# A change to a kernel

A Trainium2 kernel in Tile for eight cores. Each change is traced through the code before it is run; then its result is given, and at the end why.

## The inputs

From the reference program:

~~~python
D_MODEL = 1024
BATCH = 1
SEQ = 512
DEPTH = 1
CHUNK = 64
Q_BLOCK = 128
D_A = D_MODEL // 2
N_A = 64
H_A = D_A // N_A
LORA_W = max(32, int(round(1.8 * D_A ** 0.5 / 32)) * 32)
LORA_A = max(32, int(round(1.8 * D_A ** 0.5 / 32)) * 32)
LORA_G = max(32, int(round(0.6 * D_A ** 0.8 / 32)) * 32)
LNX_EPS = 64e-5
D_B = D_MODEL // 2
HD_B = 64
H_B = D_B // HD_B
D_FF = ((8 * D_MODEL // 3 + 255) // 256) * 256
RMS_EPS = 1e-6
SHIFT_COLS = 3 * D_A + LORA_W + LORA_A + LORA_G
FOX_COLS = 3 * D_B + H_B
IN_COLS = SHIFT_COLS + FOX_COLS + 2 * D_MODEL
kernel_name = "rwkv7_fox_gated_macaron_block"
~~~

The reference program's inputs, by name, type and shape, before any split over the cores:

~~~text
x: bfloat16 [1, 512, 1024]
ffn1_norm: bfloat16 [1, 1024]
ffn1_w1: bfloat16 [1, 1024, 2816]
ffn1_w3: bfloat16 [1, 1024, 2816]
ffn1_w2: bfloat16 [1, 2816, 1024]
mix_norm: bfloat16 [1, 1024]
w_in: bfloat16 [1, 1024, 5288]
shift_mu: bfloat16 [1, 1696]
rwkv_w0: bfloat16 [1, 512]
rwkv_w_up: bfloat16 [1, 32, 512]
rwkv_a0: bfloat16 [1, 512]
rwkv_a_up: bfloat16 [1, 32, 512]
rwkv_g_up: bfloat16 [1, 96, 512]
rwkv_k_k: bfloat16 [1, 512]
rwkv_k_a: bfloat16 [1, 512]
rwkv_r_k: bfloat16 [1, 8, 64]
rwkv_lnx_g: bfloat16 [1, 512]
rwkv_lnx_b: bfloat16 [1, 512]
rwkv_proj: bfloat16 [1, 512, 1024]
fox_f_bias: bfloat16 [1, 8]
fox_q_norm: bfloat16 [1, 64]
fox_k_norm: bfloat16 [1, 64]
fox_proj: bfloat16 [1, 512, 1024]
w_out: bfloat16 [1, 1024, 1024]
ffn2_norm: bfloat16 [1, 1024]
ffn2_w1: bfloat16 [1, 1024, 2816]
ffn2_w3: bfloat16 [1, 1024, 2816]
ffn2_w2: bfloat16 [1, 2816, 1024]
final_norm: bfloat16 [1024]
~~~

## The kernel

This version passes the check below. Parts that the changes do not touch are left out, as marked.

~~~python
import numpy as np
import ml_dtypes
from contextlib import ExitStack
from concourse import bass, mybir
BF = mybir.dt.bfloat16
F32 = mybir.dt.float32
AF = mybir.ActivationFunctionType
OP = mybir.AluOpType
AX = mybir.AxisListType
GROUPS = [list(range(8))]
ALL = ("core_a", "core_b", "hbm")
RMS_EPS = 1e-6
LNX_EPS = 64e-5
DEC = float(np.exp(-0.5))
HS = [slice(0, 256), slice(256, 512)]
ORDER = """
proj_T2.0 norm_sum.0 norm_pow.0 proj_T1.0 norm_sum.1 norm_spread.0 norm_pow.1 proj_T1.1 norm_copy.0 u1.0 norm_spread.1
u2.0 s1a.0 hold proj_T2.1 norm_copy.1 s1b.0 s2a.0 u1.1 sqk.0 pz.0 s2b.0 s1a.1 pk.0 u2.1 tw.0 s1b.1 tha.0 pw.0 kin.0
sqk.1 pz.1 rn.0 tw.1 pk.1 pv.0 thw.0 asg.0 kin.1 tha.1 rspread.0 rn.1 scan.0 s2a.1 pw.1 vv.0 asg.1 kkn.0 rspread.1
thw.1 kmod.0 bt0.0 proj_T3.1 em.0 scan.1 inclf ep.0 kmod.1 PC.0 bt.0 ep.1 kq.0 kkn.1 PC.1 em.1 ar0.0 proj_T3.0 kq.1
bt0.1 ar0.1 s2b.1 rkp0.1 bt.1 pT.0 u3.1 pA.0 pT.1 rkp1.1 pA.1 ar1.0 proj_T0.0 s3a.1 aT0.0 D0.0 rkp0.0 ar1.1 pr.0 D1.0
pr.1 aT1.0 proj_T0.1 rkp1.0 D0.1 aT0.1 lz.10 pE.0 D1.1 proj_vf.1 E0.0 aT1.1 lZ.10 pE.1 lz.11 pv.1 u3.0 E0.1 ld.10 vv.1
# ... lines 23 to 32 left out
BUSY = (4, 4)
# ... lines 34 to 46 left out
def _dbg(nc, name, ap):
    pass
# ... lines 49 to 68 left out
def kernel(tc, ins, outs):
    nc = tc.nc
    V, S, G, T = nc.vector, nc.scalar, nc.gpsimd, nc.tensor
# ... lines 72 to 83 left out
    with ExitStack() as es:
        sb = es.enter_context(tc.tile_pool(name="sb", bufs=1))
        wk = es.enter_context(tc.tile_pool(name="wk", bufs=3))
        pa = es.enter_context(tc.tile_pool(name="pa", bufs=4, space=bass.MemoryType.PSUM))
        pb = es.enter_context(tc.tile_pool(name="pb", bufs=4, space=bass.MemoryType.PSUM))
        def PA(shape, dt=F32):
            return pa.tile(shape, dt, name="pa")
        def PB(shape, dt=F32):
            return pb.tile(shape, dt, name="pb")
        PC_ = PB
        def sbt(shape, dt, name, tag=None):
            return sb.tile(shape, dt, name=name, tag=tag) if tag else sb.tile(shape, dt, name=name)
        def load(o_, i_, eng=None):
            return (eng or nc.sync).dma_start(out=o_, in_=i_)
# ... lines 98 to 125 left out
        identf = sbt([128, 128], F32, "identf")
# ... lines 127 to 136 left out
        def level_operand(i):
            z = sbt([128, 4, 128], BF, f"Z{i}")
            V.memset(z[:], 0.0)
            odd = lambda t: t.rearrange("p (n two b) -> p n two b", two=2, b=2 << i)[:, :, 1, :]
            for c in range(4):
                V.tensor_copy(odd(z[:, c, :]), odd(ident[:]))
            Zt.append([z[:, 0:2, :], z[:, 2:4, :]])
        for i in range(2):
            level_operand(i)
        def w2_tiles(n):
            return sbt([128, 8, 2, 128], BF, n + "p", tag="w2p"), sbt([96, 8, 128], BF, n + "r", tag="w2r")
        def load_w2(ts, src):
            sr = src.rearrange("(r q) c -> r q c", q=352)
            load(ts[0][:].rearrange("p r j c -> p r (j c)"), sr[:, 0:256, :].rearrange("r (p j) c -> p r (j c)", j=2))
            load(ts[1][:], sr[:, 256:352, :].rearrange("r p c -> p r c"))
        win = ins["w_in"][0]
        wiT = {}
        def load_wi(name, pieces, gate=None):
            M = sum(n for n, _ in pieces)
            t = sbt([128, 8, M], BF, "wi_" + name, tag="wi_" + name)
            if gate:
                gate(t[0:1, 0, 0:1])
            at = 0
            for n, src in pieces:
                load(t[:, :, at:at + n], kp(win[:, src]))
                at += n
            wiT[name] = (t, M)
# ... lines 164 to 196 left out
        ET = mybir.EngineType
        order_ = {ET.PE, ET.DVE, ET.Activation}
        def rstd(ms, n, name, scale):
            t = wk.tile([128, 4], F32, name="rin")
            V.tensor_scalar(out=t[:, 0:n], in0=ms, scalar1=scale, scalar2=RMS_EPS, op0=OP.mult, op1=OP.add)
            r = sbt([128, n], F32, name)
            G.tensor_tensor(r[:], t[:, 0:n], nhalf[:, 0:n], op=OP.pow)
            return r
        def spread(ps, r, n, M=128):
            for c in range(n):
                T.matmul(ps[0:M, c * 128:(c + 1) * 128], lhsT=r[:, c:c + 1].broadcast_to([128, M]), rhs=identf[:], start=True, stop=True)
        hid = [sbt([128, 8, 512], BF, f"hid{m}") for m in range(2)] + [[sbt([96, 8, 256], BF, f"hid2{h}") for h in range(2)]]
        hid_list = [hid[0][:], hid[1][:], hid[2][0][:], hid[2][1][:]]
        BC = "R p f -> S p R f"
        hds = [sbt([128, 512], BF, f"hd{m}", tag=f"hd{m}") for m in range(3)]
        def cols_of(m):
            return slice(m, 256, 2) if m < 2 else slice(256, 352)
        def mm(ps, m, w, x_, ks):
            for k in ks:
                T.matmul(ps[0:96 if m == 2 else 128, :], lhsT=w[k // 4][:, k % 4, cols_of(m)], rhs=x_(k), start=(k == 0), stop=(k == 7))
        def fin(m, halves, rs, rsh):
            M = 96 if m == 2 else 128
            an = [wk.tile([128, 256], F32, name="an") for _ in halves]
            sl = [wk.tile([128, 256], BF, name="sl") for _ in halves]
# ... lines 221 to 229 left out
        def send(m, h):
            src = hds[2][0:96, HS[h]] if m == 2 else hds[m][:]
            dst = hid[2][h][:] if m == 2 else hid[m][:]
            sem = ccs[0].sems[m if m < 2 else 2 + h]
            inc = ccs[0].remote_dma_broadcast_einops(dst, src, remote_sem=sem, repeat=BC)
            ccs[0].wait_inc(sem, inc, acquire=[dst])
        ccs = [None]
        def share(h, px, xnew, gain, xall, cc, sem, tag):
            xb = sbt([128, 260], BF, f"xb{tag}{h}", tag=f"xb{h}")
            sq = wk.tile([128, 256], BF, name="sq")
            S.activation(sq[:], px, AF.Square)
            V.tensor_scalar(out=xb[:, 0:256], in0=px, scalar1=gain, scalar2=None, op0=OP.mult)
            ps = PB([128, 2])
            for j in range(2):
                T.matmul(ps[:, j:j + 1], lhsT=sq[:, j * 128:(j + 1) * 128], rhs=onesb[:, 0:1], start=True, stop=True)
            V.tensor_copy(xb[:, 256:258], ps[:])
            V.tensor_tensor(xb[:, 258:260], ps[:], xb[:, 256:258], op=OP.subtract)
            inc = cc.remote_dma_broadcast_einops(xall[h], xb[:], remote_sem=sem, repeat=BC)
            cc.wait_inc(sem, inc, acquire=[xall[h]])
            S.activation(xnew[:, HS[h]], px, AF.Copy)
        def busy(n):
            if n:
                ps = PB([128, 512])
                for i in range(n):
                    T.matmul(ps[:], lhsT=scratch[:, 0:128], rhs=scratch[:], start=True, stop=True)
        def total(xall, tag):
            st = wk.tile([128, 2], F32, name="st")
            V.tensor_reduce(out=st[:], in_=xall[:, :, 256:260].rearrange("p r (l c) -> p c r l", l=2), axis=AX.XY, op=OP.add)
            return rstd(st[:], 2, tag, 1.0 / 1024)
        def norm_half(rc, h, rs, rsh):
            pr = PB([128, 256])
            spread(pr, rc, 2)
            S.activation(rs[:, HS[h]], pr[:], AF.Copy)
            S.activation(rsh[:, HS[h]], pr[:], AF.Copy, scale=0.5)
        hT = sbt([128, 8, 512], BF, "hT", tag="zall")
        ss = sbt([128, 4, 2], F32, "ss")
        g1 = sbt([128, 8], F32, "g1")
        rs0 = sbt([128, 512], F32, "rs0", tag="lnq")
        rsh0 = sbt([128, 512], F32, "rsh0", tag="uT1")
        x1 = sbt([128, 512], F32, "x1")
        omu = sbt([128, 4], F32, "omu")
        misc = sbt([128, 8], F32, "misc")
        x1t = sbt([128, 2, 8, 260], BF, "xall1", tag="xall1")
        xall1 = [x1t[:, h] for h in range(2)]
        with tc.collective(replica_groups=GROUPS, shared_outs=hid_list + xall1, sems=6) as cc, tc.manual_schedule(engines=order_ | {ET.Pool}):
            ccs[0] = cc
            S.activation(silu_warm[:], silu_warm[:], AF.Silu)
            ptg = PB([128, 8], BF)
            T.transpose(ptg[:], g1b[:], ident[0:8, 0:8])
            V.tensor_copy(g1[:], ptg[:])
            def squares(i):
                junk = wk.tile([128, 1024], BF, name="junk", bufs=1)
                S.activation(junk[:, 0:512], xt[i][:, 0:512], AF.Square, accum_out=ss[:, i, 0:1])
                junk = wk.tile([128, 512], BF, name="junk2", bufs=1)
                V.scalar_tensor_tensor(out=junk[:], in0=xt[i][:, 512:], scalar=1.0, in1=xt[i][:, 512:],
                                       op0=OP.mult, op1=OP.mult, accum_out=ss[:, i, 1:2])
            squares(0)
            for i in range(4):
                pt, pu = PB([128, 5, 128], BF), PA([128, 3, 128], BF)
                for k in range(8):
                    T.transpose(pt[:, k, :] if k < 5 else pu[:, k - 5, :], xt[i][:, k * 128:(k + 1) * 128], ident[:])
                ts = slice(i * 128, i * 128 + 128)
                V.tensor_tensor(hT[:, 0:5, ts], pt[:], g1[:, 0:5].unsqueeze(2).broadcast_to([128, 5, 128]), op=OP.mult)
                for k in range(5, 8):
                    S.activation(hT[:, k, ts], pu[:, k - 5, :], AF.Copy, scale=g1[:, k:k + 1])
            for i in range(1, 4):
                squares(i)
            sst = wk.tile([128, 4], F32, name="sst")
            V.tensor_tensor(sst[:], ss[:, :, 0], ss[:, :, 1], op=OP.add)
            rt1 = rstd(sst[:], 4, "rt1", 1.0 / 1024)
            rhl = [sbt([128, 4], BF, f"rt1{q}") for q in range(2)]
            V.tensor_copy(rhl[0][:], rt1[:])
            V.tensor_tensor(rhl[1][:], rt1[:], rhl[0][:], op=OP.subtract)
            xh = [lambda k, h=h: hT[:, k, HS[h]] for h in range(2)]
            xw = lambda k: hT[:, k, :]
# ... lines 305 to 315 left out
            for c in range(4):
                for q, t in enumerate(rhl):
                    T.matmul(prs[:, c * 128:(c + 1) * 128], lhsT=t[:, c:c + 1].broadcast_to([128, 128]), rhs=ident[:], start=(q == 0), stop=(q == 1))
            S.activation(rs0[:], prs[:], AF.Copy)
            S.activation(rsh0[:], prs[:], AF.Copy, scale=0.5)
            mm(b1, 1, w3a, xw, range(4, 8))
            mm(a1, 1, w1a, xw, range(8))
# ... lines 323 to 331 left out
            V.tensor_copy(cols[:], colsb[:])
            V.tensor_scalar(out=omu[:], in0=cols[:, 0:4], scalar1=-1.0, scalar2=1.0, op0=OP.mult, op1=OP.add)
            for j, c, m_, a_ in ((0, 3, 0.5, 0.0), (1, 4, 0.5, 0.0), (2, 6, 0.5, 0.0), (3, 6, -0.5, 1.0), (4, 8, 0.125, 0.0)):
                V.tensor_scalar(out=misc[:, j:j + 1], in0=cols[:, c:c + 1], scalar1=m_, scalar2=a_, op0=OP.mult, op1=OP.add)
            S.activation(silu_warm[:], silu_warm[:], AF.Exp)
            for i in range(2, 6):
                level_operand(i)
            pd = [PA([128, 256]) for h in range(2)]
            def down(m, h, rows=range(8)):
                for r in rows:
                    if m < 2:
                        T.matmul(pd[h][:], lhsT=w2a[0][:, r, m, :], rhs=hid[m][:, r, HS[h]], start=(m + r == 0), stop=False)
                    else:
                        T.matmul(pd[h][:], lhsT=w2a[1][:, r, :], rhs=hid[2][h][:, r, :], start=False, stop=(r == 7))
            down(0, 0)
            down(0, 1)
            for i in range(4):
                T.matmul(pd[i // 2][:, (i % 2) * 128:(i % 2 + 1) * 128], lhsT=xc[:, i, :], rhs=ident[:], start=False, stop=False)
            down(1, 0)
            down(2, 0)
            down(1, 1, range(5))
            share(0, pd[0][:], x1, cols[:, 10:11], xall1, cc, cc.sems[4], "1")
            down(1, 1, range(5, 8))
            down(2, 1)
            share(1, pd[1][:], x1, cols[:, 10:11], xall1, cc, cc.sems[5], "1")
            busy(4)
        steps = {}
        def st(name):
            def add(f):
                assert name not in steps
                steps[name] = f
            return add
        P = {}
        rs1 = sbt([128, 512], F32, "rs1", tag="rs")
# ... lines 366 to 377 left out
        PC = sbt([64, 4], F32, "PC")
# ... lines 379 to 383 left out
        RH = sbt([128, 4, 128], BF, "RH")
        vv = sbt([128, 4, 128], BF, "vv")
        D = [sbt([128, 2, 128], BF, f"D{g}") for g in range(2)]
        E = [sbt([128, 2, 128], BF, f"E{g}") for g in range(2)]
# ... lines 388 to 390 left out
        Q = sbt([64, 4, 64], BF, "Q")
        rt = sbt([64, 4, 128], BF, "rt")
        X = sbt([64, 4, 64], BF, "X")
        ysend = sbt([128, 512], BF, "ysend")
        GG = sbt([128, 4, 64], BF, "GG")
        BB = sbt([128, 4, 64], BF, "BB")
# ... lines 397 to 410 left out
        C = lambda n: ct[:, offs[n][0]:offs[n][0] + offs[n][1]]
# ... lines 412 to 416 left out
        w1b, w3b = [[sbt([128, 4, 352], BF, f"{n}b{h}", tag=f"{n}a{h}") for h in range(2)] for n in ("w1", "w3")]
        w2b = w2_tiles("w2b")
        def hold(ap):
            V.memset(ap, 0.0)
        def late_loads():
# ... lines 422 to 435 left out
            for h in range(2):
                load(w1b[h][:], kp(ins["ffn2_w1"][0][h * 512:(h + 1) * 512, :]))
                load(w3b[h][:], kp(ins["ffn2_w3"][0][h * 512:(h + 1) * 512, :]))
            load_w2(w2b, ins["ffn2_w2"][0])
        @st("inclf")
        def _(): G.tensor_copy(inclf[:], C("incl"))
        def project(key, name, h):
            w, M = wiT[name]
            ps = P[key, h] = PA([128, 256])
            for k in range(8):
                T.matmul(ps[0:M, :], lhsT=w[:, k, :], rhs=xall1[h][:, k, 0:256], start=(k == 0), stop=(k == 7))
        def scaled(key, name, h):
            M = wiT[name][1]
            V.tensor_tensor(uT[name][0:M, HS[h]], P[key, h][0:M, :], rs1[0:M, HS[h]], op=OP.mult)
        def shift_a(u, s, M, c, h):
            S.activation(s[0:M, HS[h]], u[0:M, HS[h]], AF.Copy, scale=omu[0:M, c:c + 1])
        def shift_b(u, s, M, c, h):
            a = h * 256
            lo = max(a, 1)
            V.scalar_tensor_tensor(out=s[0:M, lo:a + 256], in0=u[0:M, lo - 1:a + 255], scalar=cols[0:M, c:c + 1],
                                   in1=s[0:M, lo:a + 256], op0=OP.mult, op1=OP.add)
        def half_steps(h):
            hs, cs2 = HS[h], slice(2 * h, 2 * h + 2)
            @st(f"proj_T1.{h}")
            def _(): project("T1", "T1", h)
            @st(f"norm_sum.{h}")
            def _():
                t, q = wk.tile([128, 2], F32, name="st"), wk.tile([128, 4], F32, name="rin")
                V.tensor_reduce(out=t[:], in_=xall1[h][:, :, 256:260].rearrange("p r (l c) -> p c r l", l=2), axis=AX.XY, op=OP.add)
                V.tensor_scalar(out=q[:, 0:2], in0=t[:], scalar1=1.0 / 1024, scalar2=RMS_EPS, op0=OP.mult, op1=OP.add)
                P["rin", h] = q
            @st(f"norm_pow.{h}")
            def _(): G.tensor_tensor(rc1[h][:], P["rin", h][:, 0:2], nhalf[:, 0:2], op=OP.pow)
            @st(f"norm_spread.{h}")
            def _():
                P["rs", h] = PB([128, 256])
                spread(P["rs", h], rc1[h], 2)
            @st(f"norm_copy.{h}")
            def _(): S.activation(rs1[:, hs], P["rs", h][:], AF.Copy)
            @st(f"u1.{h}")
            def _(): scaled("T1", "T1", h)
            if h == 0:
                @st("hold")
                def _(): late_loads()
            @st(f"s1a.{h}")
            def _(): shift_a(uT["T1"], s1, 128, 0, h)
            @st(f"s1b.{h}")
            def _(): shift_b(uT["T1"], s1, 128, 0, h)
            @st(f"tw.{h}")
            def _(): S.activation(tw[64:96, hs], s1[64:96, hs], AF.Tanh)
            @st(f"pw.{h}")
            def _():
                P["pw", h] = PB([64, 256])
                T.matmul(P["pw", h][:], lhsT=waup[64:96, :], rhs=tw[64:96, hs], start=True, stop=True)
            @st(f"thw.{h}")
            def _(): S.activation(thw[:, hs], P["pw", h][:], AF.Tanh, scale=0.5, bias=misc[0:64, 0:1])
            @st(f"scan.{h}")
            def _():
                for c in (2 * h, 2 * h + 1):
                    V.tensor_tensor_scan(out=cs[:, c, :], data0=onesf[0:64, :], data1=thw[:, c * 128:(c + 1) * 128],
                                         initial=0.0, op0=OP.add, op1=OP.add)
            @st(f"sqk.{h}")
            def _(): S.activation(sqk[:, hs], s1[0:64, hs], AF.Square, scale=cols[0:64, 5:6])
            @st(f"pk.{h}")
            def _():
                P["pk", h] = PB([128, 2])
                for i in range(2):
                    T.matmul(P["pk", h][:, i:i + 1], lhsT=sqk[:, (2 * h + i) * 128:(2 * h + i + 1) * 128], rhs=onesb[0:64, 0:1], start=True, stop=True)
            @st(f"kin.{h}")
            def _(): V.tensor_scalar(out=kin[:, cs2], in0=P["pk", h][:], scalar1=1e-24, scalar2=None, op0=OP.max)
            @st(f"rn.{h}")
            def _(): G.tensor_tensor(rn[:, cs2], kin[:, cs2], nhalf[:, 0:2], op=OP.pow)
            @st(f"pz.{h}")
            def _():
                P["pz", h] = PB([64, 256])
                T.matmul(P["pz", h][:], lhsT=waup[96:128, :], rhs=s1[96:128, hs], start=True, stop=True, tile_position=(96, 0))
            @st(f"tha.{h}")
            def _(): S.activation(tha[:, hs], P["pz", h][:], AF.Tanh, scale=0.5, bias=misc[0:64, 1:2])
            @st(f"asg.{h}")
            def _(): G.tensor_scalar(out=asg[:, hs], in0=tha[:, hs], scalar1=0.5, scalar2=0.5, op0=OP.mult, op1=OP.add)
            @st(f"rspread.{h}")
            def _():
                P["rn", h] = PB([64, 256])
                spread(P["rn", h], rn[:, cs2], 2, 64)
            @st(f"ep.{h}")
            def _(): S.activation(ep[:, cs2, 1:129], cs[:, cs2, :], AF.Exp, scale=-DEC / 2)
            @st(f"em.{h}")
            def _(): S.activation(em[:, cs2, :], cs[:, cs2, :], AF.Exp, scale=DEC / 2)
            @st(f"kkn.{h}")
            def _(): V.scalar_tensor_tensor(out=kkn[:, hs], in0=s1[0:64, hs], scalar=cols[0:64, 5:6], in1=P["rn", h][:], op0=OP.mult, op1=OP.mult)
            @st(f"ar0.{h}")
            def _(): V.tensor_tensor(ar[:, cs2, 0, :], c2(kkn, h), ep[:, cs2, 0:128], op=OP.mult)
            @st(f"bt0.{h}")
            def _(): V.tensor_tensor(bt0[:, hs], kkn[:, hs], asg[:, hs], op=OP.mult)
            @st(f"bt.{h}")
            def _(): V.tensor_tensor(bt[:, cs2, :], c2(bt0, h), em[:, cs2, :], op=OP.mult)
            @st(f"kmod.{h}")
            def _(): G.tensor_scalar(out=kmod[:, hs], in0=tha[:, hs], scalar1=misc[0:64, 2:3], scalar2=misc[0:64, 3:4], op0=OP.mult, op1=OP.add)
            @st(f"kq.{h}")
            def _(): G.tensor_tensor(kq[:, hs], s1[0:64, hs], kmod[:, hs], op=OP.mult)
            @st(f"PC.{h}")
            def _(): S.activation(PC[:, cs2], cs[:, cs2, 127], AF.Exp, scale=-DEC / 2)
        def ev(t, i):
            b = 1 << i
            return t.rearrange("p c (n two b) -> p c n two b", two=2, b=b)
        def pk_(t, i):
            return t.rearrange("p c (n b) -> p c n b", b=1 << i)
        def inverse_steps(g):
            g2 = slice(2 * g, 2 * g + 2)
            @st(f"pA.{g}")
            def _():
                P["pA", g] = PB([128, 2, 128])
                for j in range(2):
                    T.matmul(P["pA", g][:, j, :], lhsT=ar[:, 2 * g + j, 0, :], rhs=bt[:, 2 * g + j, :], start=True, stop=True)
            @st(f"D0.{g}")
            def _(): V.tensor_tensor(D[g][:], P["pA", g][:], bcm("dm0"), op=OP.mult)
            @st(f"D1.{g}")
            def _(): V.tensor_tensor(D[g][:], D[g][:], id2, op=OP.add)
            @st(f"pT.{g}")
            def _():
                P["pT", g] = PB([128, 2, 128])
                for j in range(2):
                    T.matmul(P["pT", g][:, j, :], lhsT=bt[:, 2 * g + j, :], rhs=ar[:, 2 * g + j, 0, :], start=True, stop=True)
            @st(f"aT0.{g}")
            def _(): V.tensor_tensor(aT[:, g2, 0:128], P["pT", g][:], bcm("strict"), op=OP.mult)
            @st(f"pE.{g}")
            def _():
                P["pE", g] = PB([128, 2, 128], BF)
                for j in range(2):
                    T.transpose(P["pE", g][:, j, :], D[g][:, j, :], ident[:])
            @st(f"E0.{g}")
            def _(): S.activation(E[g][:], P["pE", g][:], AF.Copy)
        def level_steps(i, g):
            Z = Zt[i - 1][g]
# ... lines 570 to 572 left out
            def _():
                bank = PB([128, 512])
                views["pz"] = pz = bank[:, 0:128].rearrange("p (c s) -> p c s", c=2)
                views["pd"] = bank[:, 128:256].rearrange("p (c s) -> p c s", c=2)
                for j in range(2):
                    T.matmul(pz[:, j, :], lhsT=aT[:, 2 * g + j, 0:128], rhs=Dv[:, j, :, 0, :], start=True, stop=True)
            @st(f"lZ.{i}{g}")
            def _():
                zm = C(f"z{i}").rearrange("p (n b) -> p n b", b=1 << i).unsqueeze(1).broadcast_to([128, 2, 64 >> i, 1 << i])
                V.tensor_tensor(Zv[:, :, :, 0, :], pk_(views["pz"], i), zm, op=OP.mult)
            if i < 6:
                @st(f"ld.{i}{g}")
                def _():
                    pd = views["pd"]
                    for j in range(2):
                        if g == 1:
                            T.matmul(pd[:, j, :], lhsT=ident[:], rhs=Dv[:, j, :, 0, :], start=True, stop=False)
                        T.matmul(pd[:, j, :], lhsT=E[g][:, j, :], rhs=Zv[:, j, :, 0, :], start=(g == 0), stop=True)
                @st(f"lD.{i}{g}")
                def _():
                    pdv = pk_(views["pd"], i)
                    if g == 0:
                        V.tensor_tensor(Dv[:, :, :, 0, :], Dv[:, :, :, 0, :], pdv, op=OP.add)
                    else:
                        S.activation(Dv[:, :, :, 0, :], pdv, AF.Copy)
            @st(f"le.{i}{g}")
            def _():
                views["pe"] = pe = PB([128, 2, 64])
                for j in range(2):
                    T.matmul(pe[:, j, :], lhsT=Z[:, j, :], rhs=Ev[:, j, :, 1, :], start=True, stop=True)
            @st(f"lE.{i}{g}")
            def _(): S.activation(Ev[:, :, :, 1, :], pk_(views["pe"][:], i), AF.Copy)
        def value_steps(h):
            hs, cs2 = HS[h], slice(2 * h, 2 * h + 2)
            @st(f"proj_T2.{h}")
            def _(): project("T2", "T2", h)
            @st(f"u2.{h}")
            def _(): scaled("T2", "T2", h)
            @st(f"s2a.{h}")
            def _(): shift_a(uT["T2"], s2, 128, 1, h)
            @st(f"s2b.{h}")
            def _(): shift_b(uT["T2"], s2, 128, 1, h)
            @st(f"kt.{h}")
            def _(): V.tensor_tensor(kt[:, cs2, :], c2(kq, h), em[:, cs2, :], op=OP.mult)
            @st(f"ar1.{h}")
            def _(): V.tensor_tensor(ar[:, cs2, 1, :], c2(s2, h), ep[:, cs2, 1:129], op=OP.mult)
            @st(f"rkp0.{h}")
            def _(): G.tensor_scalar(out=rkp[:, hs], in0=kq[:, hs], scalar1=cols[0:64, 7:8], scalar2=None, op0=OP.mult)
            @st(f"rkp1.{h}")
            def _(): G.tensor_tensor(rkp[:, hs], rkp[:, hs], s2[0:64, hs], op=OP.mult)
            @st(f"pm.{h}")
            def _():
                P["pm", h] = PB([128, 2, 256])
                for j in range(2):
                    c = 2 * h + j
                    T.matmul(P["pm", h][:, j, :], lhsT=kt[:, c, :], rhs=ar[:, c, :, :].rearrange("p a b -> p (a b)"), start=True, stop=True)
            @st(f"kT.{h}")
            def _(): V.tensor_tensor(kT[:, cs2, :], P["pm", h][:], bcm("amk"), op=OP.mult)
            @st(f"pv.{h}")
            def _():
                P["pv", h] = PB([128, 2, 128])
                for j in range(2):
                    c = 2 * h + j
                    T.matmul(P["pv", h][:, j, :], lhsT=s2[64:128, c * 128:(c + 1) * 128], rhs=C("ic")[64:128, :], start=True, stop=True)
            @st(f"vv.{h}")
            def _(): S.activation(vv[:, cs2, :], P["pv", h][:], AF.Copy)
            @st(f"pr.{h}")
            def _():
                P["pr", h] = PB([128, 2, 128])
                for j in range(2):
                    T.matmul(P["pr", h][:, j, :], lhsT=bt[:, 2 * h + j, :], rhs=ar[:, 2 * h + j, 1, :], start=True, stop=True)
            @st(f"aT1.{h}")
            def _(): V.tensor_tensor(aT[:, cs2, 128:256], P["pr", h][:], bcm("incl"), op=OP.mult)
            @st(f"ptk.{h}")
            def _():
                P["ptk", h] = ptk = PB([128, 2, 192], BF)
                for j in range(2):
                    c = 2 * h + j
                    T.transpose(ptk[:, j, 0:64], bt[:, c, :], ident[0:64, 0:64])
                    T.transpose(ptk[:, j, 64:128], kt[:, c, :], ident[0:64, 0:64])
                    T.transpose(ptk[:, j, 128:192], ar[:, c, 0, :], ident[0:64, 0:64])
            @st(f"tk.{h}")
            def _(): S.activation(aT[:, cs2, 256:320], P["ptk", h][:, :, 0:64], AF.Copy)
            @st(f"tk2.{h}")
            def _(): S.activation(tk[:, cs2, :], P["ptk", h][:, :, 64:128], AF.Copy)
            @st(f"RH0.{h}")
            def _(): S.activation(RH[:, cs2, 0:64], P["ptk", h][:, :, 128:192], AF.Copy, scale=-1.0)
            @st(f"pav.{h}")
            def _():
                P["pav", h] = PB([128, 2, 64])
                for j in range(2):
                    T.matmul(P["pav", h][:, j, :], lhsT=kT[:, 2 * h + j, 0:128], rhs=vv[:, 2 * h + j, 64:128], start=True, stop=True)
            @st(f"RH1.{h}")
            def _(): S.activation(RH[:, cs2, 64:128], P["pav", h][:], AF.Copy)
        def gate_steps(h):
            hs, cs2 = HS[h], slice(2 * h, 2 * h + 2)
            @st(f"proj_T3.{h}")
            def _(): project("T3", "T3", h)
            @st(f"u3.{h}")
            def _(): scaled("T3", "T3", h)
            @st(f"s3a.{h}")
            def _(): shift_a(uT["T3"], s3, 96, 2, h)
            @st(f"s3b.{h}")
            def _(): shift_b(uT["T3"], s3, 96, 2, h)
            @st(f"sg0.{h}")
            def _(): S.activation(sg[:, hs], s3[0:96, hs], AF.Tanh, scale=0.5)
            @st(f"sg1.{h}")
            def _(): G.tensor_scalar(out=sg[:, hs], in0=sg[:, hs], scalar1=0.5, scalar2=0.5, op0=OP.mult, op1=OP.add)
            @st(f"pg.{h}")
            def _():
                P["pg", h] = PB([128, 2, 66])
                for j in range(2):
                    c = 2 * h + j
                    T.matmul(P["pg", h][:, j, 0:64], lhsT=sg[:, c * 128:(c + 1) * 128], rhs=gup[:], start=True, stop=True)
                    T.matmul(P["pg", h][:, j, 64:65], lhsT=rkp[:, c * 128:(c + 1) * 128], rhs=onesb[0:64, 0:1], start=True, stop=True)
            @st(f"gt.{h}")
            def _():
                S.activation(gt[:, cs2, :], P["pg", h][:, :, 0:64], AF.Copy)
                S.activation(bon[:, cs2], P["pg", h][:, :, 64], AF.Copy)
            @st(f"GG.{h}")
            def _(): G.tensor_tensor(GG[:, cs2, :], gt[:, cs2, :], lnx[:, 0, :].unsqueeze(1).broadcast_to([128, 2, 64]), op=OP.mult)
            @st(f"BB0.{h}")
            def _():
                for c in (2 * h, 2 * h + 1):
                    V.scalar_tensor_tensor(out=BB[:, c, :], in0=vv[:, c, 0:64], scalar=bon[:, c:c + 1], in1=lnx[:, 1, :], op0=OP.mult, op1=OP.add)
            @st(f"BB1.{h}")
            def _(): G.tensor_tensor(BB[:, cs2, :], BB[:, cs2, :], gt[:, cs2, :], op=OP.mult)
        def summary_steps(g):
            g2 = slice(2 * g, 2 * g + 2)
            @st(f"pwu.{g}")
            def _():
                P["pwu", g] = PB([128, 2, 128])
                for j in range(2):
                    T.matmul(P["pwu", g][:, j, :], lhsT=E[g][:, j, :], rhs=RH[:, 2 * g + j, :], start=True, stop=True)
            @st(f"wu.{g}")
            def _(): V.tensor_copy(wu[:, g2, :], P["pwu", g][:])
            @st(f"pq.{g}")
            def _():
                P["pq", g] = pq = PB([64, 2, 192])
                for j in range(2):
                    c = 2 * g + j
                    T.matmul(pq[:, j, :], lhsT=wu[:, c, 0:64], rhs=aT[:, c, 128:320], start=True, stop=True)
            @st(f"Q.{g}")
            def _(): V.tensor_tensor(Q[:, g2, :], P["pq", g][:, :, 128:192], ident[0:64, 0:64].unsqueeze(1).broadcast_to([64, 2, 64]), op=OP.add)
            @st(f"rt.{g}")
            def _(): V.tensor_tensor(rt[:, g2, :], P["pq", g][:, :, 0:128], ar[:, g2, 1, :], op=OP.add)
        def state_steps(c):
            @st(f"px.{c}")
            def _():
                P["px", c] = px = PB([64, 64])
                T.matmul(px[:], lhsT=aT[:, c, 256:320], rhs=wu[:, c, 64:128], start=True, stop=False)
                T.matmul(px[:], lhsT=tk[:, c, :], rhs=vv[:, c, 64:128], start=False, stop=(c == 0))
                if c:
                    T.matmul(px[:], lhsT=Q[:, c, :], rhs=X[:, c, :], start=False, stop=True)
            @st(f"X.{c + 1}")
            def _(): V.tensor_scalar(out=X[:, c + 1, :], in0=P["px", c][:], scalar1=PC[:, c:c + 1], scalar2=None, op0=OP.mult)
        def out_steps(g):
            @st(f"py.{g}")
            def _():
                P["py", g] = py = PB([128, 2, 64])
                for j in range(2):
                    c = 2 * g + j
                    T.matmul(py[:, j, :], lhsT=aT[:, c, 128:256], rhs=wu[:, c, 64:128], start=True, stop=False)
                    T.matmul(py[:, j, :], lhsT=kT[:, c, 128:256], rhs=vv[:, c, 64:128], start=False, stop=(c == 0))
                    if c:
                        T.matmul(py[:, j, :], lhsT=rt[:, c, :], rhs=X[:, c, :], start=False, stop=True)
            @st(f"yj.{g}")
            def _():
                for j in range(2):
                    S.activation(yj[:, 2 * g + j, :], P["py", g][:, j, :], AF.Square, scale=0.125, accum_out=yst[:, g, j:j + 1])
            @st(f"yv.{g}")
            def _(): V.tensor_scalar(out=yst[:, g, 0:2], in0=yst[:, g, 0:2], scalar1=LNX_EPS, scalar2=None, op0=OP.add)
            @st(f"yr.{g}")
            def _(): G.tensor_tensor(yst[:, g, 2:4], yst[:, g, 0:2], nhalf[:, 0:2], op=OP.pow)
            @st(f"yn.{g}")
            def _():
                for j in range(2):
                    V.scalar_tensor_tensor(out=yn[:, 2 * g + j, :], in0=P["py", g][:, j, :], scalar=yst[:, g, 2 + j:3 + j], in1=GG[:, 2 * g + j, :],
                                           op0=OP.mult, op1=OP.mult)
            @st(f"yb.{g}")
            def _(): V.tensor_tensor(yn[:, 2 * g:2 * g + 2, :], yn[:, 2 * g:2 * g + 2, :], BB[:, 2 * g:2 * g + 2, :], op=OP.add)
            @st(f"pyt.{g}")
            def _():
                P["pyt", g] = PB([64, 2, 128], BF)
                for j in range(2):
                    T.transpose(P["pyt", g][:, j, :], yn[:, 2 * g + j, :], ident[:])
            @st(f"ysa.{g}")
            def _(): S.activation(ysend[0:64, HS[g]], P["pyt", g][:].rearrange("p a b -> p (a b)"), AF.Copy)
        def fox_half(h):
            h2 = slice(2 * h, 2 * h + 2)
            @st(f"proj_T0.{h}")
            def _(): project("T0", "T0", h)
            @st(f"u0.{h}")
            def _(): scaled("T0", "T0", h)
            @st(f"proj_vf.{h}")
            def _():
                P["vf", h] = PA([128, 2, 65])
                for i in range(2):
                    for k in range(8):
                        T.matmul(P["vf", h][:, i, :], lhsT=xall1[h][:, k, i * 128:(i + 1) * 128], rhs=wiT["vf"][0][:, k, :],
                                 start=(k == 0), stop=(k == 7))
            @st(f"vf.{h}")
            def _():
                V.tensor_tensor(fx[:, 0, h2], P["vf", h][:, :, 64], rc1[h][:], op=OP.mult)
                V.tensor_tensor(vf[:, h2, :], P["vf", h][:, :, 0:64], rc1[h][:].unsqueeze(2).broadcast_to([128, 2, 64]), op=OP.mult)
        def fox_steps():
            @st("lnexp")
            def _(): S.preload_act_table_set("natural_log_exp_and_others")
            @st("fx0")
            def _(): V.tensor_scalar(out=fx[:, 0, :], in0=fx[:, 0, :], scalar1=cols[:, 9:10], scalar2=None, op0=OP.add)
            @st("fx1")
            def _():
                S.activation(fx[:, 1, :], fx[:, 0, :], AF.Abs)
                S.activation(fx[:, 2, :], fx[:, 1, :], AF.Exp, scale=-1.0)
                S.activation(fx[:, 3, :], fx[:, 2, :], AF.Ln, bias=onesf[:, 0:1])
            @st("fx2")
            def _():
                V.scalar_tensor_tensor(out=lfp[:, 0:4], in0=fx[:, 0, :], scalar=0.0, in1=fx[:, 3, :], op0=OP.min, op1=OP.subtract)
                V.tensor_tensor_scan(out=lfp[:, 5:8], data0=onesf[:, 0:3], data1=lfp[:, 0:3], initial=0.0, op0=OP.mult, op1=OP.add)
            @st("pcum")
            def _():
                P["pcum"] = PA([4, 128])
                T.matmul(P["pcum"][:], lhsT=lfp[:, 0:4], rhs=inclf[:], start=True, stop=False)
                T.matmul(P["pcum"][:], lhsT=lfp[:, 4:8], rhs=onesf[:], start=False, stop=True)
            @st("cums")
            def _(): S.activation(cums[:], P["pcum"][:], AF.Copy, scale=-1.0)
            @st("cumload")
            def _(): load(kn[64:65, :], cums[:])
            @st("sqq")
            def _(): S.activation(sqq[:], uT["T0"][:], AF.Square)
            @st("pn")
            def _():
                P["pn"] = PA([128, 512])
                T.matmul(P["pn"][:], lhsT=C("bd"), rhs=sqq[:], start=True, stop=True)
            @st("lnq")
            def _(): S.activation(lnq[:], P["pn"][:], AF.Ln, bias=epst[:, 0:1])
            @st("rsq")
            def _(): S.activation(rsq[:], lnq[:], AF.Exp, scale=-0.5)
            @st("qn0")
            def _(): G.tensor_scalar(out=qn[0:64, :], in0=uT["T0"][0:64, :], scalar1=misc[0:64, 4:5], scalar2=None, op0=OP.mult)
            @st("qn1")
            def _(): G.tensor_tensor(qn[0:64, :], qn[0:64, :], rsq[0:64, :], op=OP.mult)
            @st("kn")
            def _(): V.scalar_tensor_tensor(out=kn[0:64, :], in0=uT["T0"][64:128, :], scalar=cols[64:128, 8:9], in1=rsq[64:128, :], op0=OP.mult, op1=OP.mult)
        def score_steps(i):
# ... lines 818 to 823 left out
            def _():
                P["pS", i] = pS = PA([128, 512])
                T.matmul(pS[:, 0:n], lhsT=qn[:, i * 128:n], rhs=kn[:, 0:n], start=True, stop=False)
                T.matmul(pS[:, i * 128:n], lhsT=ident[:], rhs=C("causal"), start=False, stop=True)
            @st(f"max.{i}")
            def _(): V.tensor_reduce(out=sm[:, 0:1], in_=P["pS", i][:, 0:n], axis=AX.X, op=OP.max, negate=True)
            @st(f"exp.{i}")
            def _(): S.activation(pr[:], P["pS", i][:, 0:n], AF.Exp, bias=sm[:, 0:1], accum_out=sm[:, 1:2])
            @st(f"dg.{i}")
            def _():
                V.reciprocal(sm[:, 2:3], sm[:, 1:2])
                V.tensor_scalar(out=dg[:], in0=ident[:], scalar1=sm[:, 2:3], scalar2=None, op0=OP.mult)
            @st(f"pP.{i}")
            def _():
                P["pP", i] = PA([128, 512])
                for j in range(i + 1):
                    T.matmul(P["pP", i][:, j * 128:(j + 1) * 128], lhsT=pr[:, j * 128:(j + 1) * 128], rhs=dg[:], start=True, stop=True)
            @st(f"prT.{i}")
            def _(): S.activation(prT[:], P["pP", i][:, 0:n], AF.Copy)
            @st(f"po.{i}")
            def _():
                if i % 2 == 0:
                    P["po", i // 2] = PA([64, 2, 128])
                for j in range(i + 1):
                    T.matmul(P["po", i // 2][:, i % 2, :], lhsT=vf[:, j, :], rhs=prT[:, j * 128:(j + 1) * 128], start=(j == 0), stop=(j == i))
            if i % 2:
                @st(f"ysb.{i // 2}")
                def _(): V.tensor_copy(ysend[64:128, HS[i // 2]], P["po", i // 2][:].rearrange("p a b -> p (a b)"))
        def gate(j, n):
            @st(f"proj_{n}")
            def _():
                w = wiT[n][0]
                P[n] = PA([128, 512])
                for k in range(8):
                    T.matmul(P[n][:], lhsT=w[:, k, :], rhs=x1t[:, :, k, 0:256], start=(k == 0), stop=(k == 7))
            @st(f"u_{n}")
            def _(): V.tensor_tensor(uT[n][:], P[n][:], rs1[:], op=OP.mult)
# ... lines 861 to 887 left out
        def _(): G.tensor_scalar(out=wo[:], in0=wo[:], scalar1=0.5, scalar2=None, op0=OP.mult)
# ... lines 889 to 891 left out
        def _(): S.preload_act_table_set("silu_and_others")
        @st("tg")
        def _():
            for j, n in enumerate(("ga", "gb")):
                S.activation(tg[:, j, :], uT[n][:], AF.Tanh, scale=0.5)
        order = ORDER.split() or list(steps)
        assert sorted(order) == sorted(steps)
        with tc.manual_schedule(engines={ET.PE, ET.DVE, ET.Activation, ET.Pool, ET.SP}):
            for name in order:
                steps[name]()
        yall = [sbt([128, 8, 256], BF, f"yall{h}", tag=f"yall{h}")[:] for h in range(2)]
        x2t = sbt([128, 2, 8, 260], BF, "xall2")
        xall2 = [x2t[:, h] for h in range(2)]
        zt = sbt([128, 2, 8, 256], BF, "zall", tag="zall")
        zall = [zt[:, h] for h in range(2)]
        x2 = sbt([128, 512], F32, "x2")
        x2T = sbt([128, 4, 128], F32, "x2T")
        def to_tokens(h):
            pxT = PB([128, 2, 128])
            for i in range(2):
                T.matmul(pxT[:, i, :], lhsT=x2[:, (2 * h + i) * 128:(2 * h + i + 1) * 128], rhs=identf[:], start=True, stop=True)
            S.activation(x2T[:, 2 * h:2 * h + 2, :], pxT[:], AF.Copy)
        with tc.collective(replica_groups=GROUPS, shared_outs=yall + zall + xall2, sems=6) as cc, tc.manual_schedule(engines=order_):
            for g in range(2):
                inc = cc.remote_dma_broadcast_einops(yall[g], ysend[:, HS[g]], remote_sem=cc.sems[g], repeat=BC)
                cc.wait_inc(cc.sems[g], inc, acquire=[yall[g]])
            zs = hds[0]
            busy(BUSY[0])
            for h in range(2):
                hs = HS[h]
                pya, pyb = PA([128, 256]), PA([128, 256])
                for r in range(8):
                    T.matmul(pya[:], lhsT=pp[0:64, r, :], rhs=yall[h][0:64, r, :], start=(r == 0), stop=(r == 7))
                for r in range(8):
                    T.matmul(pyb[:], lhsT=pp[64:128, r, :], rhs=yall[h][64:128, r, :], start=(r == 0), stop=(r == 7))
                z0 = wk.tile([128, 256], BF, name="z0")
                z1 = wk.tile([128, 256], BF, name="z1")
                V.scalar_tensor_tensor(out=z0[:], in0=tg[:, 0, hs], scalar=1.0, in1=pya[:], op0=OP.add, op1=OP.mult)
                V.scalar_tensor_tensor(out=z1[:], in0=tg[:, 1, hs], scalar=1.0, in1=pyb[:], op0=OP.add, op1=OP.mult)
                V.tensor_tensor(zs[:, hs], z0[:], z1[:], op=OP.add)
                inc = cc.remote_dma_broadcast_einops(zall[h], zs[:, hs], remote_sem=cc.sems[2 + h], repeat=BC)
                cc.wait_inc(cc.sems[2 + h], inc, acquire=[zall[h]])
            px2 = [PA([128, 256]) for h in range(2)]
            for h in range(2):
                T.matmul(px2[h][:], lhsT=identf[:], rhs=x1[:, HS[h]], start=True, stop=False)
            busy(BUSY[1])
            for h in range(2):
                for k in range(8):
                    T.matmul(px2[h][:], lhsT=wo[:, k, :], rhs=zall[h][:, k, :], start=False, stop=(k == 7))
                share(h, px2[h][:], x2, cols[:, 11:12], xall2, cc, cc.sems[4 + h], "2")
            to_tokens(0)
            to_tokens(1)
        rs2t = sbt([128, 512], F32, "rs2", tag="rs")
        rsh2t = sbt([128, 512], F32, "rsh2", tag="uT1")
        rs2, rsh2 = [[t[:, h] for h in HS] for t in (rs2t, rsh2t)]
        e3t = sbt([128, 2, 8, 260], BF, "ev3", tag="xall1")
        ev3 = [e3t[:, h] for h in range(2)]
        ss3 = sbt([128, 4], F32, "ss3")
        with tc.collective(replica_groups=GROUPS, shared_outs=hid_list + ev3, sems=6) as cc, tc.manual_schedule(engines=order_):
            ccs[0] = cc
            xh = [lambda k, h=h: xall2[h][:, k, 0:256] for h in range(2)]
            xw = lambda k: x2t[:, :, k, 0:256]
            def split(m, h):
                a, b = PA([128, 256]), PA([128, 256])
                mm(a, m, w1b, xh[h], range(8))
                mm(b, m, w3b, xh[h], range(8))
                return h, a[:], b[:]
            rc2 = [total(xall2[h], f"rc2{h}") for h in range(2)]
            ab0 = split(0, 0)
            norm_half(rc2[0], 0, rs2t, rsh2t)
# ... lines 962 to 966 left out
            a1, b1 = PB([128, 512]), PB([128, 512])
            mm(a1, 1, w1b, xw, range(8))
            mm(b1, 1, w3b, xw, range(8))
            fin(1, [(h, a1[:, HS[h]], b1[:, HS[h]]) for h in range(2)], rs2, rsh2)
            send(1, None)
            a2, b2 = PA([128, 512]), PA([128, 512])
            mm(a2, 2, w1b, xw, range(8))
            mm(b2, 2, w3b, xw, range(8))
            fin(2, [(h, a2[:, HS[h]], b2[:, HS[h]]) for h in range(2)], rs2, rsh2)
            S.preload_act_table_set("sqrt_and_others")
            pd = [PB([128, 128]) for i in range(4)]
            def down01(i):
                for m in range(2):
                    for r in range(8):
                        T.matmul(pd[i][:], lhsT=hid[m][:, r, i * 128:(i + 1) * 128], rhs=w2b[0][:, r, m, :], start=(m + r == 0), stop=False)
            def down2(i):
                for r in range(8):
                    T.matmul(pd[i][:], lhsT=hid[2][i // 2][:, r, (i % 2) * 128:(i % 2 + 1) * 128], rhs=w2b[1][:, r, :], start=False, stop=(r == 7))
            mine = [sbt([128, 260], BF, f"mine{h}", tag=f"xb{h}") for h in range(2)]
            def finish(i):
                h, j = i // 2, i % 2
                x3 = wk.tile([128, 128], F32, name="x3")
                V.tensor_tensor(x3[:], pd[i][:], x2T[:, i, :], op=OP.add)
                jk = wk.tile([128, 128], BF, name="x3s")
                S.activation(jk[:], x3[:], AF.Square, accum_out=ss3[:, i:i + 1])
                V.tensor_tensor(mine[h][:, j * 128:(j + 1) * 128], x3[:], gfin[:], op=OP.mult)
                if j:
                    V.tensor_copy(mine[h][:, 256:258], ss3[:, i - 1:i + 1])
                    V.tensor_tensor(mine[h][:, 258:260], ss3[:, i - 1:i + 1], mine[h][:, 256:258], op=OP.subtract)
                    inc = cc.remote_dma_broadcast_einops(ev3[h], mine[h][:], remote_sem=cc.sems[4 + h], repeat=BC)
                    cc.wait_inc(cc.sems[4 + h], inc, acquire=[ev3[h]])
            down01(0)
            down01(1)
            down01(2)
            down2(0)
            finish(0)
            down2(1)
            finish(1)
            down01(3)
            down2(2)
            finish(2)
            down2(3)
            finish(3)
        with tc.manual_schedule(engines=order_):
            for h in range(2):
                st3 = wk.tile([128, 2], F32, name="st")
                V.tensor_reduce(out=st3[:], in_=ev3[h][:, :, 256:260].rearrange("p r (l c) -> p c r l", l=2), axis=AX.XY, op=OP.add)
                r3 = wk.tile([128, 2], F32, name="r3")
                S.activation(r3[:], st3[:], AF.Sqrt, scale=1.0 / 1024, bias=epst[:, 0:1])
                V.reciprocal(r3[:], r3[:])
                for j in range(2):
                    i = 2 * h + j
                    of = sbt([128, 8, 128], BF, f"of{i}", tag="wi_" + ("T1", "T2", "ga", "gb")[i])
                    sl = slice(j * 128, (j + 1) * 128)
                    V.tensor_scalar(out=of[:, 0:5, :], in0=ev3[h][:, 0:5, sl], scalar1=r3[:, j:j + 1], scalar2=None, op0=OP.mult)
                    S.activation(of[:, 5:8, :], ev3[h][:, 5:8, sl], AF.Copy, scale=r3[:, j:j + 1])
                    load(out[0, i * 128:(i + 1) * 128, :], of[:].rearrange("p a b -> p (a b)"))
~~~

## The check

Each version is built for the chip and then run in the instruction-level simulator with its race detector on. The run must end, and the outputs must be finite and agree with the reference within bounds. A version can fail by a data race, a semaphore race, a deadlock, NaN or inf, wrong values, a read of memory that it has not written, or a refusal by the build. The simulator fills memory that was never written with NaN and refuses most reads of bytes that still belong to an earlier tile. Tile gives a tile its slot at its first write; tiles of one tag take their slots in the order in which the code first writes them, while other ready work may be reordered; a deadlock over slots is found when the kernel is built.

## Change 1, to the kernel above

~~~diff
--- before.py
+++ after.py
@@ -242,9 +242,8 @@
             ps = PB([128, 2])
             for j in range(2):
                 T.matmul(ps[:, j:j + 1], lhsT=sq[:, j * 128:(j + 1) * 128], rhs=onesb[:, 0:1], start=True, stop=True)
-            V.tensor_copy(xb[:, 256:258], ps[:])
-            V.tensor_tensor(xb[:, 258:260], ps[:], xb[:, 256:258], op=OP.subtract)
-            inc = cc.remote_dma_broadcast_einops(xall[h], xb[:], remote_sem=sem, repeat=BC)
+            V.tensor_copy(xb[:, 256:260].bitcast(F32), ps[:])
+            inc = cc.remote_dma_broadcast_einops(xall[h].bitcast(mybir.dt.int32), xb[:].bitcast(mybir.dt.int32), remote_sem=sem, repeat=BC)
             cc.wait_inc(sem, inc, acquire=[xall[h]])
             S.activation(xnew[:, HS[h]], px, AF.Copy)
         def busy(n):
@@ -254,7 +253,7 @@
                     T.matmul(ps[:], lhsT=scratch[:, 0:128], rhs=scratch[:], start=True, stop=True)
         def total(xall, tag):
             st = wk.tile([128, 2], F32, name="st")
-            V.tensor_reduce(out=st[:], in_=xall[:, :, 256:260].rearrange("p r (l c) -> p c r l", l=2), axis=AX.XY, op=OP.add)
+            V.tensor_reduce(out=st[:], in_=xall[:, :, 256:260].bitcast(F32).rearrange("p r c -> p c r"), axis=AX.X, op=OP.add)
             return rstd(st[:], 2, tag, 1.0 / 1024)
         def norm_half(rc, h, rs, rsh):
             pr = PB([128, 256])
@@ -461,7 +460,7 @@
             @st(f"norm_sum.{h}")
             def _():
                 t, q = wk.tile([128, 2], F32, name="st"), wk.tile([128, 4], F32, name="rin")
-                V.tensor_reduce(out=t[:], in_=xall1[h][:, :, 256:260].rearrange("p r (l c) -> p c r l", l=2), axis=AX.XY, op=OP.add)
+                V.tensor_reduce(out=t[:], in_=xall1[h][:, :, 256:260].bitcast(F32).rearrange("p r c -> p c r"), axis=AX.X, op=OP.add)
                 V.tensor_scalar(out=q[:, 0:2], in0=t[:], scalar1=1.0 / 1024, scalar2=RMS_EPS, op0=OP.mult, op1=OP.add)
                 P["rin", h] = q
             @st(f"norm_pow.{h}")
@@ -905,12 +904,12 @@
         zt = sbt([128, 2, 8, 256], BF, "zall", tag="zall")
         zall = [zt[:, h] for h in range(2)]
         x2 = sbt([128, 512], F32, "x2")
-        x2T = sbt([128, 4, 128], F32, "x2T")
-        def to_tokens(h):
+        x2T = sbt([128, 2, 128], F32, "x2T")
+        def to_tokens():
             pxT = PB([128, 2, 128])
             for i in range(2):
-                T.matmul(pxT[:, i, :], lhsT=x2[:, (2 * h + i) * 128:(2 * h + i + 1) * 128], rhs=identf[:], start=True, stop=True)
-            S.activation(x2T[:, 2 * h:2 * h + 2, :], pxT[:], AF.Copy)
+                T.matmul(pxT[:, i, :], lhsT=x2[:, i * 128:(i + 1) * 128], rhs=identf[:], start=True, stop=True)
+            S.activation(x2T[:], pxT[:], AF.Copy)
         with tc.collective(replica_groups=GROUPS, shared_outs=yall + zall + xall2, sems=6) as cc, tc.manual_schedule(engines=order_):
             for g in range(2):
                 inc = cc.remote_dma_broadcast_einops(yall[g], ysend[:, HS[g]], remote_sem=cc.sems[g], repeat=BC)
@@ -939,14 +938,12 @@
                 for k in range(8):
                     T.matmul(px2[h][:], lhsT=wo[:, k, :], rhs=zall[h][:, k, :], start=False, stop=(k == 7))
                 share(h, px2[h][:], x2, cols[:, 11:12], xall2, cc, cc.sems[4 + h], "2")
-            to_tokens(0)
-            to_tokens(1)
+            to_tokens()
         rs2t = sbt([128, 512], F32, "rs2", tag="rs")
         rsh2t = sbt([128, 512], F32, "rsh2", tag="uT1")
         rs2, rsh2 = [[t[:, h] for h in HS] for t in (rs2t, rsh2t)]
         e3t = sbt([128, 2, 8, 260], BF, "ev3", tag="xall1")
         ev3 = [e3t[:, h] for h in range(2)]
-        ss3 = sbt([128, 4], F32, "ss3")
         with tc.collective(replica_groups=GROUPS, shared_outs=hid_list + ev3, sems=6) as cc, tc.manual_schedule(engines=order_):
             ccs[0] = cc
             xh = [lambda k, h=h: xall2[h][:, k, 0:256] for h in range(2)]
@@ -976,24 +973,27 @@
             S.preload_act_table_set("sqrt_and_others")
             pd = [PB([128, 128]) for i in range(4)]
             def down01(i):
+                if i >= 2:
+                    T.matmul(pd[i][:], lhsT=x2[:, i * 128:(i + 1) * 128], rhs=identf[:], start=True, stop=False)
                 for m in range(2):
                     for r in range(8):
-                        T.matmul(pd[i][:], lhsT=hid[m][:, r, i * 128:(i + 1) * 128], rhs=w2b[0][:, r, m, :], start=(m + r == 0), stop=False)
+                        T.matmul(pd[i][:], lhsT=hid[m][:, r, i * 128:(i + 1) * 128], rhs=w2b[0][:, r, m, :], start=(i < 2 and m + r == 0), stop=False)
             def down2(i):
                 for r in range(8):
                     T.matmul(pd[i][:], lhsT=hid[2][i // 2][:, r, (i % 2) * 128:(i % 2 + 1) * 128], rhs=w2b[1][:, r, :], start=False, stop=(r == 7))
             mine = [sbt([128, 260], BF, f"mine{h}", tag=f"xb{h}") for h in range(2)]
             def finish(i):
                 h, j = i // 2, i % 2
-                x3 = wk.tile([128, 128], F32, name="x3")
-                V.tensor_tensor(x3[:], pd[i][:], x2T[:, i, :], op=OP.add)
+                if h:
+                    x3 = pd[i]
+                else:
+                    x3 = wk.tile([128, 128], F32, name="x3")
+                    V.tensor_tensor(x3[:], pd[i][:], x2T[:, i, :], op=OP.add)
                 jk = wk.tile([128, 128], BF, name="x3s")
-                S.activation(jk[:], x3[:], AF.Square, accum_out=ss3[:, i:i + 1])
+                S.activation(jk[:], x3[:], AF.Square, accum_out=mine[h][:, 256:260].bitcast(F32)[:, j:j + 1])
                 V.tensor_tensor(mine[h][:, j * 128:(j + 1) * 128], x3[:], gfin[:], op=OP.mult)
                 if j:
-                    V.tensor_copy(mine[h][:, 256:258], ss3[:, i - 1:i + 1])
-                    V.tensor_tensor(mine[h][:, 258:260], ss3[:, i - 1:i + 1], mine[h][:, 256:258], op=OP.subtract)
-                    inc = cc.remote_dma_broadcast_einops(ev3[h], mine[h][:], remote_sem=cc.sems[4 + h], repeat=BC)
+                    inc = cc.remote_dma_broadcast_einops(ev3[h].bitcast(mybir.dt.int32), mine[h][:].bitcast(mybir.dt.int32), remote_sem=cc.sems[4 + h], repeat=BC)
                     cc.wait_inc(cc.sems[4 + h], inc, acquire=[ev3[h]])
             down01(0)
             down01(1)
@@ -1010,7 +1010,7 @@
         with tc.manual_schedule(engines=order_):
             for h in range(2):
                 st3 = wk.tile([128, 2], F32, name="st")
-                V.tensor_reduce(out=st3[:], in_=ev3[h][:, :, 256:260].rearrange("p r (l c) -> p c r l", l=2), axis=AX.XY, op=OP.add)
+                V.tensor_reduce(out=st3[:], in_=ev3[h][:, :, 256:260].bitcast(F32).rearrange("p r c -> p c r"), axis=AX.X, op=OP.add)
                 r3 = wk.tile([128, 2], F32, name="r3")
                 S.activation(r3[:], st3[:], AF.Sqrt, scale=1.0 / 1024, bias=epst[:, 0:1])
                 V.reciprocal(r3[:], r3[:])
~~~

### Trace

1. The hunks, in order.
   - `share`: the hi/lo bf16 pair in `xb[:, 256:260]` becomes two F32 words. The broadcast source and destination are viewed as int32. Buffers `xb1{h}`/`xb2{h}` (tag `xb{h}`), `xall1`, `xall2`; sems 4 and 5.
   - `total` and `norm_sum`: the reduce reads an F32 view, over one axis instead of two.
   - `x2T` shrinks to `[128, 2, 128]`; `to_tokens()` is called once and takes one PB bank instead of two.
   - `ss3` is removed.
   - `down01(i)`: for i of 2 and 3 an fp32 matmul of `x2` opens the group; the start flag changes.
   - `finish`: for h = 1, `x3` is the PSUM tile `pd[i]`. The square sum goes straight into `mine[h]`. The broadcast is viewed as int32.
   - The last reduce reads `ev3` as F32.

2. `V.tensor_copy(xb[:, 256:260].bitcast(F32), ps[:])`. The row of `xb` is 260 × 2 = 520 bytes, which is 130 words. Column 256 is byte 512, a multiple of 4, and four bf16 elements are two F32 words, so the output is `[128, 2]` against `ps` `[128, 2]`. The Trainium skill's SBUF page requires an operand to start at a multiple of its element size; 512 meets it. The destination is in SBUF, so the PSUM narrow-write rule is not involved. The one tensor input is in PSUM, which VectorE may read. The deleted subtract was the only other reader of `ps`; no wait was written by hand for it.

3. Does the int32 view of the broadcast cover the same bytes? The source is `[128, 130]` words, 520 bytes. `xall[h]` is `x1t[:, h]` with shape `[128, 8, 260]`, bf16 steps 4160, 260, 1. As int32 these are 2080, 130, 1, shape `[128, 8, 130]`. The offset for h = 1 is 2080 elements, 4160 bytes, word 1040. All steps divide by 2 and the last dimension is contiguous. `BC` names the dimensions only, so p is 128, f is 130 and R is 8 on both sides. Rank r lands at byte 520r. For r = 7 that is 3640 to 4160, the end of the half. Both sides carry one dtype, so no cast is asked for.

4. Does the wait still match the broadcast? `cc.wait_inc(sem, inc, acquire=[xall[h]])` takes `inc` from the call itself, so a count that depends on shape would follow. The acquired region is the same 4160 bytes per partition, which are also those listed in `shared_outs` through `xall1`. The view differs in dtype only. How the builder compares a destination with `shared_outs` is not printed; nothing printed contradicts the view. This stays as a residual doubt about the builder.

5. Reduces. `xall[:, :, 256:260].bitcast(F32)` has shape `[128, 8, 2]`, byte step 520 over r. After `p r c -> p c r` it is `[128, 2, 8]`, and `axis=AX.X` sums r from 0 to 7 into `[128, 2]`. The old form summed r and the two parts, hi plus lo. Word c = 0 is the square sum for tokens 0 to 127 of the half, c = 1 for 128 to 255, as in `ps[:, j:j + 1]`. `ev3` has the same layout. Any reader that still expects hi/lo would go wrong: the printed matmul readers use `0:256` only (`project`, `proj_vf`, `proj_{n}`, `xh`, `xw`), and all three reduces over columns 256 to 260 were changed. Every writer was changed also: `share` and `finish`.

6. `x2T` and `x2`. `to_tokens()` transposes `x2[:, 0:256]`, with i = 0 and 1, and `finish(0)` and `finish(1)` read `x2T[:, 0, :]` and `x2T[:, 1, :]`. For i = 2 and 3 the residual comes from `x2[:, 256:384]` and `x2[:, 384:512]`. Are those bytes written and still alive? `S.activation(xnew[:, HS[h]], px, AF.Copy)` with h = 1 writes columns 256 to 512 in the previous collective. `x2` has no shared tag, and no printed tile takes its name or slot. Tile orders the ACT write before the PE read.

7. `down01(2)`: first matmul `lhsT=x2[:, 256:384]`, `rhs=identf[:]`, `start=True`. The result is `x2.T`, tokens by features, the orientation of `pd[i]` (hid.T times w2b). Both operands are fp32, as in `to_tokens`. Then 16 matmuls with `start=(i < 2 and m + r == 0)`, which is False at every trip, then 8 of `down2(2)`, the last with stop at r = 7. The group has one start and one stop. For i = 0 the start falls at m = r = 0. Could another start clear these bits? Each `pd[i]` is a PB tile padded to its own bank; four tiles fill the four slots, and the PSUM page limits a start's clearing to the bank it writes. A bf16 group following an fp32 opening matmul accumulates fp32 words, as PSUM holds them.

8. Slot order of `pd`. First writes remain `down01(0)`, `down01(1)`, `down01(2)`, `down01(3)`. No printed PB tile comes after them. `pd[2]` and `pd[3]` are now held slightly longer, until the DVE multiply, but no later PSUM allocation waits on them. Lines 962 to 966 are left out but lie earlier and are unchanged.

9. `finish(2)`: `x3 = pd[2]`. ACT reads `x3[:]` with Square, and DVE reads it in `V.tensor_tensor(mine..., x3[:], gfin[:])`. The PSUM page says two engines on one bank and quadrant collide, even read against read. Can they overlap here? Both reads are of one tile, and Tile serialises same-bank accesses of two engines within a tensor, with semaphores made by Tile inside the manual schedule. PE meanwhile works on `pd[3]`, another bank. The DVE multiply has one PSUM input, so the second-input-zero hazard does not arise. Values: `pd[2]` already contains the residual, so Square and the multiply see the same x3 as before.

10. `accum_out=mine[h][:, 256:260].bitcast(F32)[:, j:j + 1]`. For j = 0 the word is at byte 512, for j = 1 at 516; both are aligned SBUF fp32 outputs. Do stale contents enter the sum? The removed `ss3` form likewise had no printed memset, but the deciding fact is `squares(0)`: `ss` is written only through accum_out in printed code and would be NaN if accumulated onto unwritten memory. The output therefore replaces. The two words and columns 0:128, 128:256 cover all 520 bytes before the j = 1 broadcast.

11. `mine[h]` is now first written by ACT instead of DVE. Its slot is that of `xb2{h}`, whose last reader is the broadcast in the earlier collective. Could ACT block something that broadcast needs? It is issued before this collective, and its inputs are the V writes in `share`. Its arrival precedes `rc2`, and nothing later on ACT feeds it. No cycle forms. For h = 1 the same holds at `finish(2)`.

12. Counting names: `ss3` has no remaining printed user, `to_tokens` has one caller, and `x2T` is not indexed above 1. Space shrinks in both memories.

13. Weighing: no printed line gives a fault. The riskiest access is the pair of reads of `pd[2]` and `pd[3]` by ACT and DVE, closed by Tile's same-bank ordering. Next is the int32 destination view, whose bytes match in step 3 but whose acceptance by the builder is not printed. The forecast is that the version passes.

Verdict before the run: it passes the check (chance of passing: 85 in 100).

### Result

The version passed the check.

## Why change 1 passed

A near version produced NaN or inf:

~~~text
concourse.bass_interp.WorkerFailure: Worker process crashed during simulation: 1 (exit code 1), 3 (exit code 1), 4 (exit code 1), 5 (exit code 1), 6 (exit code 1), 7 (exit code 1)
Worker 1 raised bass_rust.NonfiniteError: xb11_528 has 1 nan elements, 0.0030048076923076925%
(The other workers' errors are in this exception's `raised`, and on stderr.)
~~~

From that version to this one:

~~~diff
--- before.py
+++ after.py
@@ -244,5 +244,5 @@
                 T.matmul(ps[:, j:j + 1], lhsT=sq[:, j * 128:(j + 1) * 128], rhs=onesb[:, 0:1], start=True, stop=True)
             V.tensor_copy(xb[:, 256:260].bitcast(F32), ps[:])
-            inc = cc.remote_dma_broadcast_einops(xall[h], xb[:], remote_sem=sem, repeat=BC)
+            inc = cc.remote_dma_broadcast_einops(xall[h].bitcast(mybir.dt.int32), xb[:].bitcast(mybir.dt.int32), remote_sem=sem, repeat=BC)
             cc.wait_inc(sem, inc, acquire=[xall[h]])
             S.activation(xnew[:, HS[h]], px, AF.Copy)
@@ -461,5 +461,5 @@
             def _():
                 t, q = wk.tile([128, 2], F32, name="st"), wk.tile([128, 4], F32, name="rin")
-                V.tensor_reduce(out=t[:], in_=xall1[h][:, :, 256:260].rearrange("p r (l c) -> p c r l", l=2), axis=AX.XY, op=OP.add)
+                V.tensor_reduce(out=t[:], in_=xall1[h][:, :, 256:260].bitcast(F32).rearrange("p r c -> p c r"), axis=AX.X, op=OP.add)
                 V.tensor_scalar(out=q[:, 0:2], in0=t[:], scalar1=1.0 / 1024, scalar2=RMS_EPS, op0=OP.mult, op1=OP.add)
                 P["rin", h] = q
@@ -994,5 +994,5 @@
                 V.tensor_tensor(mine[h][:, j * 128:(j + 1) * 128], x3[:], gfin[:], op=OP.mult)
                 if j:
-                    inc = cc.remote_dma_broadcast_einops(ev3[h], mine[h][:], remote_sem=cc.sems[4 + h], repeat=BC)
+                    inc = cc.remote_dma_broadcast_einops(ev3[h].bitcast(mybir.dt.int32), mine[h][:].bitcast(mybir.dt.int32), remote_sem=cc.sems[4 + h], repeat=BC)
                     cc.wait_inc(cc.sems[4 + h], inc, acquire=[ev3[h]])
             down01(0)
~~~

The place most easily broken is `V.tensor_copy(xb[:, 256:260].bitcast(F32), ps[:])`: two fp32 words now lie in a bf16 tile. Seen as bf16, the low half of a word is arbitrary mantissa bits, and eight set exponent bits with a nonzero fraction read as NaN although the word is finite.

The near version sent `xb[:]` as bf16, and its message names `xb11_528` with 1 NaN element, 0.0030048076923076925%. That is 1 of 128 × 260 = 33280, so the count was taken in the bf16 view. The low half of one of the tile's 256 words is the likely element; the message does not give the column.

The passing version sends `xb[:].bitcast(mybir.dt.int32)` into an int32 view of `xall[h]`. The 520 bytes per row stay the same, and an integer view has no NaN to report. That a source viewed as a float type is tested for non-finite elements is inferred from the message, which names the tile but not the instruction, and from the pass of the int32 view. `mine[h]` gets the same view in `finish`.

The near version also kept `norm_sum` summing these words as four bf16 values. That would give wrong norms, on a chip as well (not run). The new `.bitcast(F32)` read, reduced over `axis=AX.X`, agrees with the writer.

The trace in hindsight. The forecast was right, but the trace never asked what a bf16 view of the fp32 words would show. Step 3 proves the int32 view covers the same bytes without seeing why it is needed, and step 13 ranks the `pd` reads as riskiest. Step 5 does close the near version's other fault by matching writers to reduces.

Step 12 is false in "Space shrinks in both memories": `pb` keeps `bufs=4` and `pa` keeps `bufs=4`, so PSUM stays at eight banks; only SBUF shrinks, `x2T` by 1024 bytes per partition.

The pass settles step 4's doubt about the int32 destination. Step 10 inferred that `accum_out` replaces from `squares(0)`, with setup lines left out; the pass agrees. It proves nothing about chip collisions in step 9.

To carry over. When fp32 words are packed into a bf16 tile and sent, check the dtype under which the send views them as well as the bytes: a float view can show NaN in a finite word's low half. Then match every reader's view to the writer's.
